# A change to a kernel

A Trainium2 kernel in raw Bass. Each change is traced through the code before it is run; then its result is given, and at the end why.

## The inputs

From the reference program:

~~~python
D_MODEL = 1024
BATCH = 1
SEQ = 512
DEPTH = 2
N_A_LAYERS = DEPTH // 2
N_B_LAYERS = DEPTH - N_A_LAYERS
CONV_WIDTH = 31
N_HEADS = 16
HEAD_DIM = D_MODEL // N_HEADS
D_FF = 4 * D_MODEL
D_PLE = 256
Q_BLOCK = 128
EPS = 1e-6
NEG_BIG = -1e30
DEPTH_2 = 1
LRU_WIDTH = 512
LRU_HEADS = 8
LRU_HEAD_DIM = LRU_WIDTH // LRU_HEADS
LRU_CONV = 4
LRU_C = 8.0
MOBA_HEADS = 8
MOBA_HEAD_DIM = 64
MOBA_WIDTH = MOBA_HEADS * MOBA_HEAD_DIM
MOBA_BLOCK = 256
MOBA_TOPK = 3
MOBA_Q_CHUNK = 16
MEM_LEN = 256
XATTN_HEADS = 4
XATTN_HEAD_DIM = 128
XATTN_WIDTH = XATTN_HEADS * XATTN_HEAD_DIM
N_BRANCH = 3
IN_COLS = 2 * LRU_WIDTH + 3 * MOBA_WIDTH + XATTN_WIDTH + N_BRANCH * D_MODEL
D_FF_2 = 3 * D_MODEL
FFN_CONV = 3
NORM_EPS = 1e-6
_drawn_inputs = setup_inputs
def setup_inputs(seed=0):
    out = dict(first_inputs(seed))
    for name, value in second_inputs(seed + 1).items():
        if name != "x":
            out[name + "_2"] = value
    return out
def setup_inputs(seed=0):
    import zlib
    import numpy as np
    out = dict(_drawn_inputs(seed))
    spreads = {}
    factors = {'mix_norm': 2.74,
     'conv_b_pw1': 5.219,
     'conv_b_dw': 2.767,
     'conv_ln_b': 5.596,
     'kv_norm': 4.45,
     'ple_norm': 8.0,
     'mix_norm_gain_2': 3.655,
     'lru_b_a_2': 29.157,
     'lru_b_x_2': 8.0,
     'mem_norm_gain_2': 8.0,
     'ffn_norm_gain_2': 10.471,
     'ffn_conv_b_2': 29.439,
     'final_norm_gain_2': 22.872,
     'lru_conv_b_2': 3.156}
    for name, (base, spread) in spreads.items():
        noise = np.random.default_rng([zlib.crc32(name.encode()), seed]).standard_normal(out[name].shape)
        drawn = base * np.exp(spread * noise) if base else spread * noise
        out[name] = __import__('jax').numpy.asarray(drawn.astype(out[name].dtype))
    for name, factor in factors.items():
        out[name] = (out[name] * factor).astype(out[name].dtype)
    return out
~~~

## The kernel

This version passes the check below. Parts that the changes do not touch are left out, as marked.

~~~python
from contextlib import ExitStack
import concourse.bass as bass
from concourse import mybir
F32 = mybir.dt.float32
F32R = mybir.dt.float32r
BF16 = mybir.dt.bfloat16
ALU = mybir.AluOpType
ACT = mybir.ActivationFunctionType
AX = mybir.AxisListType
P = 128
S = 512
D = 1024
KB = D // P
QB = S // P
# ... lines 15 to 20 left out
EPS = 1e-6
MEM = 256
HALF = 512
NEG = -1e30
# ... lines 25 to 30 stand in the diff
    ("b_pw2", 8), ("kv", 8), ("ffn0", 8), ("ffn1", 8), ("ple0", 8), ("ple1", 8), ("final1", 8),
    ("mix2", 8), ("lru_w", 16), ("lru_b", 4), ("lru_ba", 4), ("lru_bx", 4), ("lam", 4), ("memg", 8),
    ("ffn2", 8), ("cw", 24 * 3), ("cb", 24), ("final2", 8), ("slope", 8), ("b_f", 1),
]
# ... lines 35 to 39 left out
class Pos:
    def __init__(self, const, step=0, i=0):
        self.const, self.step, self.i = const, step, i
    def at(self, d=0):
        return self.const + d + self.step * self.i
    def slot(self, ring, d=0):
        return (self.const + d) % ring
    def turns(self, ring, d=0):
        assert self.step % ring == 0
        return (self.const + d) // ring + (self.step // ring) * self.i
    def plus(self, d):
        return Pos(self.const + d, self.step, self.i)
# ... lines 52 to 58 left out
def build(nc, hbm, out):
# ... lines 60 to 62 left out
        at = {"slab": led.take("slab", slabs), "blk": led.take("blk", blks)}
# ... lines 64 to 81 left out
    gv = phase(slabs=8, blks=16, rows=0)
    fox = phase(split=8, step=64, unit=8)
# ... lines 84 to 88 left out
    xat = phase(split=4, step=16, unit=4)
# ... lines 90 to 98 left out
    mob = phase(split=4, step=32, unit=4)
# ... lines 100 to 104 left out
    with ExitStack() as ctx:
        def sb(name, shape, dt=F32, where=ctx):
            return where.enter_context(nc.sbuf_tensor(name, shape, dt))
        def sem(name):
            return ctx.enter_context(nc.semaphore(name))
# ... lines 110 to 112 left out
        kT = sb("kT", [P, KB, S])
        sb("rest_of_b", [P, KB, S])
        a_hi, a_lo = sb("a_hi", [P, KB, S], F32R), sb("a_lo", [P, KB, S], F32R)
        A, B = (a_hi, a_lo), (b_hi, b_lo)
# ... lines 117 to 121 left out
        ident, identb, tri = sb("ident", [P, P]), sb("identb", [P, P], BF16), sb("tri", [P, P], BF16)
        T = sb("T", [P, 4, S])
        U = sb("U", [P, 2, S])
        acc_sq, sqb = sb("acc_sq", [P, S]), sb("sqb", [P, 2, S])
        rstd, var = sb("rstd", [P, S]), sb("var", [P, S])
        mkv = sb("mkv", [P, 4 * S])
# ... lines 128 to 134 stand in the diff
        with ExitStack() as la:
            u_pad = sb("u_pad", [P, KB, TAPS - 1 + S], F32, la)
            pool_sum = sb("pool_sum", [P, 2, S], F32, la)
            mem_raw = sb("mem_raw", [P, KB, MEM], F32, la)
            p_raw0 = sb("p_raw0", [P, 2, S], F32, la)
            p_hi0, p_lo0 = sb("p_hi0", [P, 2, S], F32R, la), sb("p_lo0", [P, 2, S], F32R, la)
        with ExitStack() as lb:
            v_s, qT = sb("v_s", [P, QB, D], F32, lb), sb("qT", [P, KB, S], F32, lb)
# ... lines 143 to 150 left out
        with ExitStack() as lc:
# ... lines 152 to 159 left out
            with ExitStack() as c3:
                qm, vm = sb("qm", [P, 4, S], F32, c3), sb("vm", [P, QB, HALF], F32, c3)
# ... lines 162 to 165 left out
        km = mkv[:, :].rearrange("p (c s) -> p c s", c=4)
# ... lines 167 to 169 left out
        prob, probT = T, (U[:, 1, :], acc_sq)
        o_sb = U[:, 0, :].rearrange("p (t n) -> p t n", t=QB)
        qs = sqb
# ... lines 173 to 175 left out
        CONV_OPS = 2 * (TAPS - POOL_TAPS + 1)
        gp = ctx.enter_context(nc.psum_tensor("gp", [P, 4, S], F32))
        ms = ctx.enter_context(nc.psum_tensor("ms", [P, 4, S], F32))
# ... lines 179 to 183 left out
        hi_done, lo_done = sem("hi_done"), sem("lo_done")
# ... lines 185 to 209 left out
        scored, biased, exped, transposed, pt_copied, pv_done, o_done, ot_done, sum_inv = (
            sem("scored"), sem("biased"), sem("exped"), sem("transposed"), sem("pt_copied"), sem("pv_done"),
            sem("o_done"), sem("ot_done"), sem("sum_inv"))
# ... lines 213 to 223 left out
        def f32(ap):
            return ap.bitcast(F32)
        def part(pos, d=0):
            r = rows_of[pos.const + d]
            assert not pos.step or rows_of[pos.const + d + pos.step] == r
            i = pos.slot(4, d)
            q, n = i % 2, SLAB // r // 2 if r else PART
# ... lines 231 to 236 stand in the diff
            def slab(pos, first):
                s = pos.slot(2)
                if not first:
                    q.wait_ge(w_lo_done, Pos(2 * pos.const, 2 * pos.step, pos.i).at(-2))
# ... lines 241 to 268 left out
            def fox_bias(j, hh, first):
                if not first:
                    q.wait_ge(biased, 8 * j - 8 + 4 * (hh + 1))
                q.dma_start(fbias[:, hh], negc_row(2 * j + hh)).then_inc(bias_ready[hh], 16)
# ... lines 273 to 281 left out
            q.wait_ge(lo_done, fox["split"] + 8)
            q.dma_start(p_raw1[:], hbm["p"][1]).then_inc(p_ready, 16)
            slabs(wo["slab"] // 2 + 3, br[2]["slab"] // 2 + 3)
            for t, name in ((wga, "w_a"), (wgx, "w_x")):
                q.wait_ge(wg_zero, 2)
                for hh in range(2):
                    q.dma_start(t[64 * hh:64 * hh + 64, :, 64 * hh:64 * hh + 64],
                                hbm[name][:, hh].rearrange("j i o -> i j o")).then_inc(wg_ready, 16)
# ... lines 290 to 296 left out
        def _(g):
            g.memset(ident[:], 0.0).then_inc(const_ready, 1)
            g.memset(identb[:], 0.0).then_inc(const_ready, 1)
            g.memset(tri[:], 0.0).then_inc(const_ready, 1)
# ... lines 301 to 308 left out
            def slab(pos):
                src, at = part(pos)
                g.wait_ge(w_hi_done, pos.at(1))
                g.tensor_tensor(at(w_lo), src, f32(at(w_hi)), ALU.subtract).then_inc(w_lo_done, 1)
# ... lines 313 to 326 left out
            def copies(q_of, at, n, base, next_slab, bias=None):
                def one(j, first):
                    for hh in range(2):
                        lo, hi = 64 * hh, 64 * hh + 64
                        if not first:
                            g.wait_ge(scored, at["step"] + 8 * j - 8 + 4 * (hh + 1))
                        if not (first and hh == 0):
                            g.wait_ge(q_copied, base + 2 * j + hh)
                            if bias:
                                g.wait_ge(mb_ready, 2 * j + hh)
                        g.tensor_copy(qs[lo:hi, hh], q_of(lo, hi, j)).then_inc(q_copied, 1)
                        if bias:
                            if not first:
                                g.wait_ge(biased, at["step"] + 8 * j - 8 + 4 * (hh + 1))
                            g.wait_ge(q_copied, base + 2 * j + hh + 1)
                            bias(j, hh)
                g.wait_ge(w_lo_done, next_slab)
                g.memset(qs[:, 0], 0.0).then_inc(q_zero, 1)
                g.memset(qs[:, 1], 0.0).then_inc(q_zero, 1)
# ... lines 346 to 413 left out
        def wait_evac(eng, pos, c):
            eng.wait_ge(evac[pos.slot(4, c)], pos.turns(4, c) + 1)
        @block.tensor
        def _(pe):
# ... lines 418 to 426 left out
            def slab_ws(sp_, bp, x, k0=0, kk=8, n=S, ready=None, hook=None):
# ... lines 428 to 430 left out
                for c in range(cc):
                    b = free_bank(bp, c)
                    for k in range(kk):
                        if ready is not None and c == 0:
                            pe.wait_ge(lo_done, ready.at(k + 1))
# ... lines 436 to 465 left out
            def stat(at, src_ready):
                pe.wait_ge(acc_done, src_ready)
                pe.matmul(ms[:, 0, :], inv_d[:], acc_sq[:], start=True, stop=True).then_inc(stat_done, 1)
# ... lines 469 to 493 left out
            for k in range(8):
                pe.wait_ge(csq_done, k + 1)
                pe.matmul(ms[:, 2, :], inv_d[:], sqb[:, k % 2], start=(k == 0), stop=(k == 7)).then_inc(cvar_done, 1)
            slab_xs(Pos(memkv["slab"] + 6), Pos(memkv["blk"] + 6), B, 2)
            gemm(pw2, B, ready=ln["split"])
            def ffn_layer(l, X, H_):
# ... lines 500 to 502 left out
                with pe.Fori(0, 3) as i:
                    for s in range(16):
                        down = s < 8
                        slab_ws(Pos(f["slab"] + 8 + s, 16, i), Pos(f["blk"] + 8 + s, 16, i),
                                H_ if down else X, ready=Pos(f["split"], 8, i) if s == 0 else None)
# ... lines 508 to 511 left out
                else:
                    pe.wait_ge(lo_done, p_split[l]["split"] + 1)
                for s in range(2):
                    slab_ws(Pos(proj[l]["slab"] + s), Pos(proj[l]["blk"] + 4 * s), (p_hi[l], p_lo[l]), kk=2)
                gemm(gate[l], X, ready=f["split"] + 32, hook=lambda: stat(gate[l], f["acc"] + 7))
            ffn_layer(0, A, B)
# ... lines 518 to 520 left out
            gemm(gq, B, ready=gate[0]["split"], hook=kv_stats)
            pe.wait_ge(lo_done, kvsplit["split"] + 8)
            pe.wait_ge(wf_split, 1)
            for k in range(8):
                m = three(ms[:, 2, :], wf_hi[:, k], wf_lo[:, k], a_hi[:, k], a_lo[:, k], k == 0, k == 7)
            m.then_inc(f_stat, 1)
            gemm(gk, A)
# ... lines 528 to 536 stand in the diff
                        pe.wait_ge(pt_copied, pos.at(s - 1))
                    for kb in range(n_of[s % per]):
                        m = pe.transpose(ms[:, 2 + s % 2, kb * P:kb * P + P], prob[:, s % 4, kb * P:kb * P + P], ident[:])
                    m.then_inc(transposed, 1)
# ... lines 541 to 555 stand in the diff
                    pe.wait_ge(o_done, pos.at(per))
# ... lines 557 to 576 stand in the diff
                if looped:
                    with pe.Fori(1, n) as j:
                        unit(Pos(t0, per, j), j, False)
                else:
# ... lines 581 to 590 stand in the diff
            def head_scores(keys):
                def scores(j, s):
# ... lines 593 to 600 stand in the diff
                    if isinstance(j, int):
                        return t[:, kb, j * P + 64 * (s // 4):j * P + 64 * (s // 4) + 64]
                    return t[:, kb, bass.ds(j * P + 64 * (s // 4), 64)]
                return v_of
            def wait_copies(base):
                def before(j, s):
# ... lines 607 to 613 stand in the diff
                stat(gqx, gate[1]["acc"] + 7)
                pe.wait_ge(fin_acc, 7)
                pe.matmul(ms[:, 2, :], inv_d[:], acc_fin, start=True, stop=True).then_inc(stat_done, 1)
                for n, sums in enumerate((acc_sq[:], acc_fin)):
                    for t in range(QB):
                        m = pe.matmul(ms[:, 1, QB * n + t:QB * n + t + 1], sums[:, t * P:t * P + P], inv_d[:, 0:1],
                                      start=True, stop=True, skip_group_check=True)
                m.then_inc(col_stat, 1)
            gemm(gqx, A, n_slabs=4, ready=fin["split"], hook=c_stats)
            for c in range(4):
# ... lines 624 to 630 stand in the diff
                    sl, bl = at["slab"] + 6 * half, at["blk"] + 8 * half
                    for s in range(4):
                        slab_ws(Pos(sl + s), Pos(bl + s), A)
                    pe.wait_ge(lo_done, ysplit + kn)
                    for s in range(2):
                        slab_ws(Pos(sl + 4 + s), Pos(bl + 4 + 2 * s), B, k0=k0, kk=4)
            branch(2, 4, xat["split"], 4)
            gemm(gxg, A)
            pe.wait_ge(wg_ready, 64)
            for j, (at, s) in enumerate(((gqm, 0), (gqm, 1), (gkm, 0), (gkm, 1))):
# ... lines 641 to 643 left out
                pe.matmul(ms[:, 0, :], wga[:, j], xc[:, j], start=True, stop=True).then_inc(l_gate, 1)
                pe.matmul(ms[:, 1, :], wgx[:, j], xc[:, j], start=True, stop=True).then_inc(l_gate, 1)
                for c in range(2):
                    slab_ws(Pos(at["slab"] + 2 * s + c), Pos(at["blk"] + 2 * s + c), A)
            for s in range(2):
                slab_xs(Pos(gvm["slab"] + 2 * s), Pos(gvm["blk"] + 4 * s), A, 4)
# ... lines 650 to 656 stand in the diff
            src = wout
            gemm(f, B, n_slabs=16, ready=src["split"], hook=lambda: stat(f, src["acc"] + 7))
            with pe.Fori(0, 2) as i:
                for s in range(24):
                    slab_ws(Pos(f["slab"] + 16 + s, 24, i), Pos(f["blk"] + 16 + s, 24, i),
                            A if s < 8 else B, ready=Pos(f["split"], 8, i) if s == 0 else None)
            for s in range(8):
                slab_ws(Pos(f["slab"] + 64 + s), Pos(f["blk"] + 64 + s), A, ready=Pos(f["split"] + 16) if s == 0 else None)
            stat(None, f["acc"] + 7)
        @block.scalar
        def _(act):
            def next_w(sp_, bp):
                if not sp_.step and sp_.const + AHEAD >= NS:
# ... lines 670 to 675 left out
                act.activation(at(w_hi), src, ACT.Copy).then_inc(w_hi_done, 1)
            def next_of(at, s, bs=None):
                next_w(Pos(at["slab"] + s), Pos(at["blk"] + (s if bs is None else bs)))
            def square(c, at):
                if c >= 3:
                    act.wait_ge(acc_done, at["acc"] + c - 2)
                dst = acc_sq[:] if c == 0 else sqb[:, c % 2]
                act.activation(dst, h[:, c], ACT.Square).then_inc(sq_done, 1)
            def prep(c, X, gain, at, ready):
                ready()
                square(c, at)
                act.activation(X[0][:, c], h[:, c], ACT.Copy, scale=col(gain, c)).then_inc(hi_done, 1)
# ... lines 688 to 694 left out
            for s in range(2):
                src, at = part(Pos(s))
                act.activation(at(w_hi), src, ACT.Copy).then_inc(w_hi_done, 1)
            act.wait_ge(par_ready, 16)
            for c in range(8):
                prep(c, A, "mix0", x0, lambda: act.wait_ge(x_ready[c // 2], 16))
            act.wait_ge(raw_ready[1], 16)
            src, at = part(Pos(2))
            act.activation(at(w_hi), src, ACT.Copy).then_inc(w_hi_done, 1)
# ... lines 704 to 707 left out
            def pw1_gates(bp, pcol):
                for s in range(2):
                    wait_evac(act, bp, 2 * s + 1)
                    act.activation(T[:, 2 * s + 1], T[:, 2 * s + 1], ACT.Sigmoid, bias=pcol("b_g1", s, 0)).then_inc(sg_done, 1)
# ... lines 712 to 737 left out
            def memory_rstd():
                act.wait_ge(mvar_done, 1)
                act.activation(U[:, 0, 0:MEM], var[:, 0:MEM], ACT.Sqrt).then_inc(mrstd_done, 1)
# ... lines 741 to 745 left out
            act.activation(b_hi[:, :, 0:MEM], mem_raw[:], ACT.Copy).then_inc(mp_hi, 1)
            act.wait_ge(p_ready, 16)
            act.activation(p_hi0[:], p_raw0[:], ACT.Copy).then_inc(mp_hi, 1)
# ... lines 749 to 754 left out
            for c in range(4):
                bp = Pos(memkv["blk"])
                wait_blk(act, bp, c)
                act.activation(mk[:, c, :], gp[:, bp.slot(4, c), 0:MEM], ACT.Copy).then_inc(evac[bp.slot(4, c)], 1)
            def memory_values(s):
                for t in range(2):
                    bp = Pos(memkv["blk"] + 4 + 2 * s)
                    wait_blk(act, bp, t)
                    act.activation(mv[:, t, 256 * s:256 * s + 256], gp[:, bp.slot(4, t), 0:256], ACT.Copy).then_inc(evac[bp.slot(4, t)], 1)
# ... lines 764 to 776 left out
            for k in range(8):
                act.wait_ge(normed, k + 1)
                if k >= 2:
                    act.wait_ge(lo_done, ln["split"] + k - 1)
                act.activation(U[:, k % 2], big[:, k], ACT.Silu, bias=col("ln_b", k), scale=col("ln_g", k)).then_inc(silu_done, 1)
                act.wait_ge(silu_done, k + 1)
                act.activation(b_hi[:, k], U[:, k % 2], ACT.Copy).then_inc(hi_done, 1)
            def add_and_prep(at, X, gain, split_at=None, bp0=None):
                for k in range(8):
                    next_of(at, k)
                    prep(k, X, gain, at, lambda: wait_evac(act, Pos(at["blk"]), k))
            add_and_prep(pw2, A, "ffn0")
            def up_hi(f, sp_, bp, fu, H_, k):
                next_w(sp_, bp)
                act.wait_ge(full, fu.at(k + 1))
                act.activation(H_[0][:, k], U[:, k % 2], ACT.Copy).then_inc(hi_done, 1)
            def last_norm_parts(c):
# ... lines 794 to 797 left out
                dst = acc_fin if c == 0 else U[:, c % 2]
                act.activation(dst, h[:, c], ACT.Square, scale=col("final1", c)).then_inc(fin_sq, 1)
                act.activation(a_hi[:, c], h[:, c], ACT.Copy, scale=fin_gain[:, c:c + 1]).then_inc(hi_done, 1)
            def ffn_layer(l, X, H_):
# ... lines 802 to 812 left out
                for k in range(8):
                    next_of(f, 56 + k)
                    prep(k, X, "ple%d" % l, f, lambda: wait_evac(act, Pos(f["blk"] + 56), k))
                for c in range(8):
# ... lines 817 to 820 left out
                    act.activation(bigs[l][:, c], gp[:, bp.slot(4, c)], ACT.Copy).then_inc(evac[bp.slot(4, c)], 1)
# ... lines 822 to 836 left out
            ffn_layer(0, A, B)
            act.wait_ge(blk_done, gate[0]["blk"] + 8)
            for s in range(8):
# ... lines 840 to 843 left out
                for k in range(2 * s, min(2 * s + 2, 8)):
                    act.activation(a_hi[:, k], h[:, k], ACT.Copy, scale=col("kv", k)).then_inc(hi_done, 1)
                if s == 4:
                    act.wait_ge(wf_ready, 16)
                    act.wait_ge(wf_zero, 2)
                    act.activation(wf_hi[:, :, 0:16], wf[:], ACT.Copy).then_inc(wf_hi_done, 1)
            for s in range(8):
                next_of(gk, s)
                if s == 0:
                    act.wait_ge(f_v, 2)
                    act.activation(T[0:16, 2], T[0:16, 1], ACT.Exp, scale=-1.0).then_inc(f_exp, 1)
# ... lines 855 to 866 stand in the diff
                    act.wait_ge(transposed, pos.at(s + 1))
                    if not fresh:
                        act.wait_ge(pv_done, pos.at(s - 1))
                    act.activation(probT[s % 2][:, 0:w], ms[:, 2 + s % 2, 0:w], ACT.Copy).then_inc(pt_copied, 1)
# ... lines 871 to 885 stand in the diff
                if looped:
                    with act.Fori(1, n) as j:
                        unit(Pos(t0, per, j), j, False)
# ... lines 889 to 903 stand in the diff
            act.wait_ge(sp_chain, 1)
            act.activation(sp[:, 1], sp[:, 0], ACT.Exp, scale=-1.0).then_inc(sp_e, 1)
            ffn_layer(1, B, A)
# ... lines 907 to 910 left out
                    act.activation(rstd[:], T[:, 1], ACT.Sqrt).then_inc(rstd_done, 1)
                    finish_col(1)
                    act.activation(var[:], var[:], ACT.Sqrt).then_inc(rstd_done, 1)
# ... lines 914 to 920 stand in the diff
                    bp = Pos(at["blk"] + 8 * half)
                    for s in range(6):
                        next_of(at, 6 * half + s, 8 * half + (s if s < 4 else 2 * s - 4))
# ... lines 924 to 932 left out
            def lru_hi(j):
                act.wait_ge(l_y, j + 1)
                act.activation(b_hi[:, j], U[:, 0], ACT.Copy).then_inc(hi_done, 1)
            for j, (at, s) in enumerate(((gqm, 0), (gqm, 1), (gkm, 0), (gkm, 1))):
# ... lines 937 to 940 left out
                for r, b in ((0, "lru_ba"), (1, "lru_bx")):
                    act.wait_ge(l_gate, 2 * j + r + 1)
                    act.activation(T[:, r], ms[:, r], ACT.Sigmoid, bias=col(b, j)).then_inc(l_act, 1)
# ... lines 944 to 950 left out
            next_of(gvm, 0, 0)
            lru_hi(3)
            next_of(gvm, 1, 4)
# ... lines 954 to 960 stand in the diff
                act.activation(a_hi[:, k], merged[:, k], ACT.Copy).then_inc(hi_done, 1)
            add_and_prep(wout, B, "ffn2")
            f = ffn2
            def gu(sp_, bp, gl, fu, k):
# ... lines 965 to 970 left out
                bias = col("cb", k) if not gl.step else par[:, bass.ds(COL["cb"] + 8 + k + 8 * i, 1)]
                act.activation(T[:, k % 2], T[:, k % 2], ACT.Gelu_apprx_tanh, bias=bias).then_inc(gelu_done, 1)
                act.wait_ge(full, fu.at(k + 1))
                act.activation(a_hi[:, k], U[:, k % 2], ACT.Copy).then_inc(hi_done, 1)
# ... lines 975 to 987 left out
        def _(v):
            def tt(o, a, b, op):
                return v.tensor_tensor(o, a, b, op)
            def stt(o, a, s, b, op0, op1):
                return v.scalar_tensor_tensor(o, a, s, b, op0, op1)
            def low(at, n, o, full_ap, hi):
                v.wait_ge(hi_done, at + n + 1)
                tt(o, full_ap, f32(hi), ALU.subtract).then_inc(lo_done, 1)
            def low_h(at, k, X, gain):
                v.wait_ge(hi_done, at["split"] + k + 1)
                stt(X[1][:, k], h[:, k], col(gain, k), f32(X[0][:, k]), ALU.mult, ALU.subtract).then_inc(lo_done, 1)
            def add_square(at, k):
# ... lines 1000 to 1004 left out
                tt(acc_sq[:], acc_sq[:], sqb[:, k % 2], ALU.add).then_inc(acc_done, 1)
            def prep(at, k, X, gain, soff=0):
                v.wait_ge(hi_done, at["split"] + soff + k + 1)
                stt(X[1][:, k], h[:, k], col(gain, k), f32(X[0][:, k]), ALU.mult, ALU.subtract).then_inc(lo_done, 1)
                add_square(at, k)
            def finish_var(at):
                v.wait_ge(eps_done, at["norm"] + 1)
                v.reciprocal(var[:], var[:]).then_inc(var_done, 1)
            def norm(at):
# ... lines 1014 to 1016 left out
                v.tensor_scalar(var[:], ms[:, 0], EPS, None, ALU.add).then_inc(eps_done, 1)
                finish_var(at)
            def norm_col(n):
                v.wait_ge(col_stat, n + 1)
                v.tensor_scalar(colv[:], ms[:, 1, 0:QB], EPS, None, ALU.add).then_inc(col_eps, 1)
                v.wait_ge(col_eps, n + 1)
                v.reciprocal(colv[:], colv[:]).then_inc(col_var, 1)
            def scaled(o, bp, c):
                wait_blk(v, bp, c)
                b = bp.slot(4, c)
                tt(o, gp[:, b], rstd[:], ALU.mult).then_inc(evac[b], 1)
            v.wait_ge(par_ready, 16)
            tt(fin_gain[:], col("final1", 0, KB), col("mix2", 0, KB), ALU.mult).then_inc(fin_gain_done, 1)
# ... lines 1030 to 1037 left out
            def pair_u(bp, i, pcol):
                for s in range(2):
                    v.wait_ge(sg_done, 2 * i + s + 1)
                    wait_evac(v, bp, 2 * s)
                    stt(u_of(2 * i + s, TAPS - 1), T[:, 2 * s], pcol("b_a1", s, 0), T[:, 2 * s + 1], ALU.add, ALU.mult).then_inc(u_done, 1)
            def conv(i, pcol, between=None):
                c0 = CONV_OPS * i
                for n in range(TAPS - POOL_TAPS):
                    for s in range(2):
                        t = POOL_TAPS + n
                        src, sum_ = u_of(2 * i + s, t), ms[:, 3 * s]
                        if n == 0:
                            v.wait_ge(u_done, 2 * i + s + 1)
                            if not isinstance(i, int) or i:
                                v.wait_ge(conv_done, c0)
                            m = v.tensor_scalar(sum_, src, pcol("w_dw", s, 8 * t), None, ALU.mult)
                        else:
                            v.wait_ge(conv_done, c0 + 2 * n + s - 1)
# ... lines 1056 to 1059 left out
                for s in range(2):
                    v.wait_ge(conv_done, c0 + CONV_OPS - 3 + s)
                    v.wait_ge(pool_conv, 2 * (POOL_TAPS - 1) * i + 2 * POOL_TAPS - 3 + s)
                    tt(u_of(2 * i + s, TAPS - 1), ms[:, 3 * s], pool_sum[:, s], ALU.add).then_inc(conv_done, 1)
# ... lines 1064 to 1073 left out
            def first_pair(n):
                next_pair(0, n)
                if n == 1:
                    v.wait_ge(mstat_done, 1)
                    v.tensor_scalar(var[:, 0:MEM], ms[:, 1, 0:MEM], EPS, None, ALU.add).then_inc(meps_done, 1)
# ... lines 1079 to 1116 left out
            def low_hid(spl, H_, k):
                v.wait_ge(hi_done, spl.at(k + 1))
                tt(H_[1][:, k], U[:, k % 2], f32(H_[0][:, k]), ALU.subtract).then_inc(lo_done, 1)
            def add_h(bp, k):
                wait_blk(v, bp, k)
                b = bp.slot(4, k)
                tt(h[:, k], gp[:, b], h[:, k], ALU.add).then_inc(evac[b], 1)
            def ffn_layer(l, X, H_):
# ... lines 1125 to 1147 left out
                for c in range(9):
                    if c < 7:
                        scaled(T[:, (c + 1) % 2], bp, c + 1)
                    if c < 8:
                        v.wait_ge(sg_done, g["sg"] + c + 1)
                        tt(T[:, 2 + c % 2], T[:, c % 2], bigs[l][:, c], ALU.mult).then_inc(gm_done, 1)
                        v.wait_ge(gm_done, g["gm"] + c + 1)
                        tt(h[:, c], h[:, c], T[:, 2 + c % 2], ALU.add).then_inc(hg_done, 1)
                    if c >= 1:
                        if l == 0:
                            prep(g, c - 1, B, "mix1")
                        else:
                            add_square(g, c - 1)
                            k = c - 1
                            v.wait_ge(hi_done, fin["split"] + k + 1)
                            stt(a_lo[:, k], h[:, k], fin_gain[:, k:k + 1], f32(a_hi[:, k]), ALU.mult, ALU.subtract).then_inc(lo_done, 1)
                            if k >= 1:
# ... lines 1165 to 1167 left out
                                tt(acc_fin, acc_fin, U[:, k % 2], ALU.add).then_inc(fin_acc, 1)
# ... lines 1169 to 1172 left out
            for k in range(8):
# ... lines 1174 to 1176 left out
                stt(qT[:, k], gp[:, b], 0.125, rstd[:], ALU.mult, ALU.mult).then_inc(evac[b], 1)
# ... lines 1178 to 1180 left out
                if k == 5:
                    v.wait_ge(wf_hi_done, 1)
                    tt(wf_lo[:, :, 0:16], wf[:], f32(wf_hi[:, :, 0:16]), ALU.subtract).then_inc(wf_split, 1)
# ... lines 1184 to 1203 left out
            def log1p_series(z, z2, pl, lk):
# ... lines 1205 to 1207 left out
                lk(stt(pl, pl, 1.0, z, ALU.add, ALU.mult))
            for k in range(8):
                scaled(kT[:, k], Pos(gk["blk"]), k)
                if k == 0:
                    v.wait_ge(f_stat, 1)
                    link(tt(f_, ms[R, 2], rstd[R], ALU.mult))
                    v.tensor_scalar(f_, f_, par[R, COL["b_f"]:COL["b_f"] + 1], None, ALU.add).then_inc(f_v, 1)
# ... lines 1215 to 1221 left out
                if k == 5:
                    link(v.tensor_scalar(f_, f_, 0.0, None, ALU.min))
                    link(stt(pl, pl, 2.0, f_, ALU.mult, ALU.subtract))
                    link(v.memset(z2, 1.0))
# ... lines 1226 to 1233 stand in the diff
                        v.wait_ge(transposed, pos.at(s - 3))
                    bias(j, s).then_inc(biased, 1)
                def N_(pos, j, s):
# ... lines 1237 to 1261 stand in the diff
                if looped:
                    with v.Fori(1, n) as j:
                        unit(Pos(t0, per, j), j, False)
# ... lines 1265 to 1271 stand in the diff
                def bias(j, s):
                    hh, qb = s // 4, s % 4
                    if qb == 0:
# ... lines 1275 to 1286 stand in the diff
                if k >= 1:
                    prep(wo, k - 1, B, "ffn1")
            low(p_split[1]["split"], 0, p_lo1[:], p_raw1[:], p_hi1[:])
# ... lines 1290 to 1300 left out
            link_sp(stt(sp[:, 6], sp[:, 4], 2.0, sp[:, 6], ALU.mult, ALU.add))
            link_sp(v.tensor_scalar(sp[:, 7], sp[:, 6], 4.0, None, ALU.mult))
            assert chain_sp[0] == SP_OPS
            ffn_layer(1, B, A)
            v.wait_ge(stat_done, fin["stat"] + 1)
            v.wait_ge(rstd_done, gate[1]["norm"])
            v.tensor_scalar(var[:], ms[:, 0], EPS, None, ALU.add).then_inc(eps_done, 1)
            finish_var(gate[1])
            v.wait_ge(var_done, gate[1]["norm"] + 1)
            tt(T[:, 1], ms[:, 2], var[:], ALU.mult).then_inc(fin_chain, 1)
            v.wait_ge(fin_chain, 1)
            v.tensor_scalar(T[:, 1], T[:, 1], EPS, None, ALU.add).then_inc(eps_done, 1)
            v.wait_ge(eps_done, fin["norm"] + 1)
            v.reciprocal(T[:, 1], T[:, 1]).then_inc(fin_chain, 1)
            v.wait_ge(fin_chain, 2)
            tt(T[:, 1], T[:, 1], var[:], ALU.mult).then_inc(var_done, 1)
            v.wait_ge(col_stat, 2)
            v.tensor_scalar(colv[:], ms[:, 1, 0:QB], EPS, None, ALU.add).then_inc(col_eps, 1)
            v.wait_ge(col_eps, 2)
            v.reciprocal(colv[:], colv[:]).then_inc(fin_chain, 1)
            v.wait_ge(fin_chain, 3)
            tt(colv2[:], ms[:, 1, QB:2 * QB], colv[:], ALU.mult).then_inc(fin_chain, 1)
            v.wait_ge(fin_chain, 4)
            v.tensor_scalar(colv2[:], colv2[:], EPS, None, ALU.add).then_inc(fin_chain, 1)
            v.wait_ge(fin_chain, 5)
            v.reciprocal(colv2[:], colv2[:]).then_inc(fin_chain, 1)
            v.wait_ge(fin_chain, 6)
            tt(colv[:], colv[:], colv2[:], ALU.mult).then_inc(col_var, 1)
            v.wait_ge(rstd_done, fin["norm"])
            for k in range(4):
                bp = Pos(gqx["blk"])
                wait_blk(v, bp, k)
# ... lines 1333 to 1339 stand in the diff
                    bp = Pos(at["blk"] + 8 * half)
                    if n != 2 and half:
                        v.wait_ge(gm_done, at["gm"] + 4)
                    for c in range(4):
                        scaled(T[:, c], bp, c)
                    for c in range(4):
# ... lines 1346 to 1348 left out
                        if n == 2:
                            tt(m, gp[:, b], T[:, c], ALU.mult).then_inc(evac[b], 1)
                        else:
                            tt(T[:, c], gp[:, b], T[:, c], ALU.mult).then_inc(evac[b], 1)
                            wait_evac(v, bp, 4 + c)
                            tt(m, m, T[:, c], ALU.add).then_inc(gm_done, 1)
            v.wait_ge(lo_done, fin["split"] + 8)
# ... lines 1356 to 1378 left out
            for j in range(4):
                v.wait_ge(l_act, 4 * j + 3)
                if j:
                    v.wait_ge(lo_done, lru["split"] + j)
# ... lines 1383 to 1389 left out
                link_l(v.tensor_tensor_scan(U[:, 1], T[:, 0], T[:, 3], 0.0, ALU.mult, ALU.add))
                v.wait_ge(gelu_done, j + 1)
                tt(U[:, 0], U[:, 1], ga[:, j], ALU.mult).then_inc(l_y, 1)
                if j == 0:
                    v.wait_ge(xa_c, 16)
                for k in range(2 * (j % 2), 2 * (j % 2) + 2):
                    if j < 2:
# ... lines 1397 to 1399 left out
                        stt(qm[:, k], gp[:, b], 0.125, rstd[:], ALU.mult, ALU.mult).then_inc(evac[b], 1)
                    else:
                        scaled(km[:, k], Pos(gkm["blk"]), k)
                low(lru["split"], j, b_lo[:, j], U[:, 0], b_hi[:, j])
            v.wait_ge(lo_done, lru["split"] + 4)
            v.wait_ge(col_done, 2)
            v_blocks(gvm, vm, 2)
            branch(0)
# ... lines 1408 to 1414 stand in the diff
            v.wait_ge(h_done, 8)
            for k in range(9):
                if k < 8:
                    add_h(Pos(wout["blk"]), k)
                if k >= 1:
                    prep(wout, k - 1, B, "ffn2")
# ... lines 1421 to 1424 left out
            def gu(bp, gl, ge, spl, k, w_of):
# ... lines 1426 to 1429 left out
                for t in range(1, 3):
                    v.wait_ge(g_chain, gl.at(3 * k + t))
                    stt(T[:, g], gpad[:, g, t:t + S], w_of(k, t), T[:, g], ALU.mult, ALU.add).then_inc(g_chain, 1)
# ... lines 1433 to 1435 left out
                tt(U[:, g], T[:, 2 + g], T[:, g], ALU.mult).then_inc(full, 1)
# ... lines 1437 to 1464 left out
    def plain(w, c0=0, c1=None, rows=8):
        per = 16 // rows
# ... lines 1467 to 1548 left out
~~~

## The check

Each version is built for the chip and then run in the instruction-level simulator with its race detector on. The run must end, and the outputs must be finite and agree with the reference within bounds. A version can fail by a data race, a semaphore race, a deadlock, NaN or inf, wrong values, a read of memory that it has not written, or a refusal by the build. The simulator fills memory that was never written with NaN and refuses most reads of bytes that still belong to an earlier tile.

## Change 1, to the kernel above

~~~diff
--- before.py
+++ after.py
@@ -25,6 +25,7 @@
 MID_TAP, GATE_TAP = 3, 7
 OUT_TAP, U_TAP = 14, 17
 TURN = 4
+STATS = 8
 ATANH = [1.0 / (2 * k + 1) for k in range(1, 9)]
 PARAM_BLOCKS = [
     ("mix0", 8), ("mix1", 8), ("b_a1", 8), ("b_g1", 8), ("w_dw", 8 * TAPS), ("b_dw", 8), ("ln_g", 8), ("ln_b", 8),
@@ -128,7 +129,7 @@
         mk = mkv[:, 0:4 * MEM].rearrange("p (c s) -> p c s", c=4)
         mv = mkv[:, 4 * MEM:].rearrange("p (t n) -> p t n", t=2)
         rcol, colv = sb("rcol", [P, QB]), sb("colv", [P, QB])
-        nmax, rsum, rinv = sb("nmax", [P, 4]), sb("rsum", [P, 4]), sb("rinv", [P, 4])
+        nmax, rsum, rinv = sb("nmax", [P, STATS]), sb("rsum", [P, STATS]), sb("rinv", [P, STATS])
         sp = sb("sp", [P, 8, 4])
         slope_of = sb("slope_of", [P, 2])
         fin_gain, colv2 = sb("fin_gain", [P, KB]), sb("colv2", [P, QB])
@@ -231,6 +232,10 @@
             src = raw[:, i // 2].rearrange("p (k c) -> p k c", k=r or 2)
             src = src[:, q:q + 1] if not r else src[:, :, q * n:q * n + n]
             return src, lambda ring: ring[:, pos.slot(RING, d)].rearrange("p (k c) -> p k c", k=r or 1)
+        def scores_of(s):
+            return (ms[:, 0], ms[:, 1], gp[:, 2], gp[:, 3])[s % 4]
+        def out_of(s):
+            return gp[:, 0, P * (s % 2):P * (s % 2) + P]
         block = ctx.enter_context(nc.Block())
         @block.sync
         def _(q):
@@ -528,9 +533,9 @@
             with pe.Fori(0, 2) as i:
                 for s in range(2):
                     slab_xs(Pos(gv["slab"] + 2 * s, 4, i), Pos(gv["blk"] + 4 * s, 8, i), A, 4)
-            def attention(at, n, s_read, n_of, scores, v_of, vw, before_unit, looped):
+            def attention(at, n, s_read, n_of, scores, v_of, vw, before_unit, looped, lag, ring):
                 t0, per = at["step"], len(n_of)
-                turn = min(TURN, per - 1)
+                turn = min(TURN - 2 + lag, per - 1)
                 def T_(pos, s):
                     pe.wait_ge(exped, pos.at(s + 1))
                     if pos.const + s - t0 >= 2 or pos.step:
@@ -541,15 +546,15 @@
                 def S_(pos, j, s, first):
                     if before_unit:
                         before_unit(j, s)
-                    if not (first and s < 2):
-                        pe.wait_ge(s_read, pos.at(s - 1))
+                    if not (first and s < ring):
+                        pe.wait_ge(s_read, pos.at(s - ring + 1))
                     scores(j, s).then_inc(scored, 1)
                 def V_(pos, j, s):
                     pe.wait_ge(pt_copied, pos.at(s + 1))
                     if pos.const + s - t0 >= 2 or pos.step:
                         pe.wait_ge(o_done, pos.at(s - 1))
                     for kb in range(n_of[s % per]):
-                        m = pe.matmul(gp[:, s % 2, 0:vw], probT[s % 2][:, kb * P:kb * P + P], v_of(j, s % per, kb),
+                        m = pe.matmul(out_of(s)[:, 0:vw], probT[s % 2][:, kb * P:kb * P + P], v_of(j, s % per, kb),
                                       start=(kb == 0), stop=(kb == n_of[s % per] - 1))
                     m.then_inc(pv_done, 1)
                 def O_(pos, j, up):
@@ -557,20 +562,20 @@
                     if not isinstance(j, int) or j > 0:
                         pe.wait_ge(lo_done, up)
                     for t in range(QB):
-                        m = pe.transpose(gp[:, 2, t * P:t * P + P], o_sb[:, t, :], ident[:])
+                        m = pe.transpose(gp[:, 1, t * P:t * P + P], o_sb[:, t, :], ident[:])
                     m.then_inc(ot_done, 1)
                 def unit(pos, j, first):
                     prev = Pos(pos.const - per, pos.step, pos.i)
                     for s in range(per):
                         S_(pos, j, s, first)
-                        if s >= 2:
-                            T_(pos, s - 2)
+                        if s >= lag:
+                            T_(pos, s - lag)
                         elif not first:
-                            T_(prev, per - 2 + s)
-                        if s >= 3:
-                            V_(pos, j, s - 3)
+                            T_(prev, per - lag + s)
+                        if s >= lag + 1:
+                            V_(pos, j, s - lag - 1)
                         elif not first:
-                            V_(prev, j - 1, per - 3 + s)
+                            V_(prev, j - 1, per - lag - 1 + s)
                         if s == turn and not first:
                             O_(prev, j - 1, at["split"] + j - 1)
                 unit(Pos(t0), 0, True)
@@ -581,10 +586,9 @@
                     for j in range(1, n):
                         unit(Pos(t0 + per * j), j, False)
                 end = Pos(t0 + per * (n - 1))
-                T_(end, per - 2)
-                V_(end, n - 1, per - 3)
-                T_(end, per - 1)
-                V_(end, n - 1, per - 2)
+                for s in range(per - lag, per):
+                    T_(end, s)
+                    V_(end, n - 1, s - 1)
                 V_(end, n - 1, per - 1)
                 O_(end, n - 1, at["split"] + n - 1)
                 pe.wait_ge(lo_done, at["split"] + n)
@@ -593,8 +597,9 @@
                     hh, qb = s // 4, s % 4
                     w = (qb + 1) * P
                     k = keys[:, j, 0:w] if isinstance(j, int) else keys[:, bass.ds(j, 1), 0:w].rearrange("p a s -> p (a s)")
-                    pe.matmul(ms[:, s % 2, 0:w], qs[:, hh, qb * P:qb * P + P], k, start=True, stop=False)
-                    return pe.matmul(ms[:, s % 2, qb * P:w], identb[:], tri[:], start=False, stop=True)
+                    o = scores_of(s)
+                    pe.matmul(o[:, 0:w], qs[:, hh, qb * P:qb * P + P], k, start=True, stop=False)
+                    return pe.matmul(o[:, qb * P:w], identb[:], tri[:], start=False, stop=True)
                 return scores
             def head_v(t):
                 def v_of(j, s, kb):
@@ -607,7 +612,9 @@
                     if s in (0, 4):
                         pe.wait_ge(q_copied, base + 2 * j + s // 4 + 1)
                 return before
-            attention(fox, 8, biased, [1, 2, 3, 4] * 2, head_scores(kT), head_v(v_s), 64, wait_copies(0), True)
+            for c in range(4):
+                wait_evac(pe, Pos(gv["blk"] + 12), c)
+            attention(fox, 8, biased, [1, 2, 3, 4] * 2, head_scores(kT), head_v(v_s), 64, wait_copies(0), True, 3, 4)
             gemm(wo, A, ready=fox["split"])
             ffn_layer(1, B, A)
             def c_stats():
@@ -624,7 +631,7 @@
                 wait_evac(pe, Pos(gqx["blk"]), c)
             def x_scores(j, s):
                 return pe.matmul(ms[:, s % 2, 0:MEM], qx[:, j, s * P:s * P + P], mk[:, j, :], start=True, stop=True)
-            attention(xat, 4, exped, [2] * 4, x_scores, lambda j, s, kb: mv[:, kb, j * P:j * P + P], P, None, False)
+            attention(xat, 4, exped, [2] * 4, x_scores, lambda j, s, kb: mv[:, kb, j * P:j * P + P], P, None, False, 2, 2)
             def branch(n, k0, ysplit, kn):
                 at = br[n]
                 for half in range(2):
@@ -650,7 +657,7 @@
             branch(0, 0, lru["split"], 4)
             for c in range(4):
                 wait_evac(pe, Pos(br[0]["blk"] + 12), c)
-            attention(mob, 4, biased, [1, 2, 3, 4] * 2, head_scores(km), head_v(vm), 64, wait_copies(16), True)
+            attention(mob, 4, biased, [1, 2, 3, 4] * 2, head_scores(km), head_v(vm), 64, wait_copies(16), True, 3, 4)
             branch(1, 4, mob["split"], 4)
             gemm(wout, A, ready=mrg["split"])
             f = ffn2
@@ -855,12 +862,12 @@
             for s in range(4):
                 next_of(gv, 2 * s, 4 * s)
                 next_of(gv, 2 * s + 1, 4 * s + 4)
-            def attention(at, X, k0, n, per, looped, exp, pt_w):
-                t0, turn = at["step"], min(TURN, per - 1)
+            def attention(at, X, k0, n, per, looped, exp, pt_w, lag, stats):
+                t0, turn = at["step"], min(TURN - 2 + lag, per - 1)
                 def E_(pos, s, fresh):
                     act.wait_ge(biased, pos.at(s + 1))
                     if not fresh:
-                        act.wait_ge(o_done, pos.at(s - 3))
+                        act.wait_ge(o_done, pos.at(s - stats + 1))
                     exp(s).then_inc(exped, 1)
                 def C_(pos, s, fresh):
                     w = pt_w[s % per]
@@ -871,15 +878,15 @@
                 def H_(j):
                     act.wait_ge(ot_done, at["unit"] + j + 1)
                     dst = X[0][:, k0 + j] if isinstance(j, int) else X[0][:, bass.ds(k0 + j, 1)].rearrange("p a s -> p (a s)")
-                    act.activation(dst, gp[:, 2], ACT.Copy).then_inc(hi_done, 1)
+                    act.activation(dst, gp[:, 1], ACT.Copy).then_inc(hi_done, 1)
                 def unit(pos, j, first):
                     prev = Pos(pos.const - per, pos.step, pos.i)
                     for s in range(per):
-                        if s >= 2:
-                            C_(pos, s - 2, first and s - 2 < 2)
+                        if s >= lag:
+                            C_(pos, s - lag, first and s - lag < 2)
                         elif not first:
-                            C_(prev, per - 2 + s, False)
-                        E_(pos, s, first and s < 4)
+                            C_(prev, per - lag + s, False)
+                        E_(pos, s, first and s < stats)
                         if s == turn and not first:
                             H_(j - 1)
                 unit(Pos(t0), 0, True)
@@ -889,15 +896,15 @@
                 else:
                     for j in range(1, n):
                         unit(Pos(t0 + per * j), j, False)
-                for s in range(per - 2, per):
+                for s in range(per - lag, per):
                     C_(Pos(t0 + per * (n - 1)), s, False)
                 H_(n - 1)
             def head_exp(s):
                 w = (s % 4 + 1) * P
                 return act.activation(prob[:, s % 4, 0:w], prob[:, s % 4, 0:w], ACT.Exp, scale=-1.0,
-                                      bias=nmax[:, s % 4:s % 4 + 1], accum_out=rsum[:, s % 4:s % 4 + 1])
+                                      bias=nmax[:, s:s + 1], accum_out=rsum[:, s:s + 1])
             causal = [P, 2 * P, 3 * P, 4 * P] * 2
-            attention(fox, A, 0, 8, 8, True, head_exp, causal)
+            attention(fox, A, 0, 8, 8, True, head_exp, causal, 3, STATS)
             add_and_prep(wo, B, "ffn1")
             act.wait_ge(p_ready, 32)
             act.activation(p_hi1[:], p_raw1[:], ACT.Copy).then_inc(hi_done, 1)
@@ -914,7 +921,7 @@
             def x_exp(s):
                 return act.activation(prob[:, s % 4, 0:MEM], ms[:, s % 2, 0:MEM], ACT.Exp,
                                       bias=nmax[:, s % 4:s % 4 + 1], accum_out=rsum[:, s % 4:s % 4 + 1])
-            attention(xat, B, 4, 4, 4, False, x_exp, [MEM] * 4)
+            attention(xat, B, 4, 4, 4, False, x_exp, [MEM] * 4, 2, 4)
             def branch(n):
                 at = br[n]
                 for half in range(2):
@@ -954,7 +961,7 @@
             next_of(gvm, 2, 4)
             next_of(gvm, 3, 8)
             branch(0)
-            attention(mob, B, 4, 4, 8, True, head_exp, causal)
+            attention(mob, B, 4, 4, 8, True, head_exp, causal, 3, STATS)
             branch(1)
             for k in range(8):
                 act.wait_ge(gm_done, br[1]["gm"] + 8)
@@ -1226,8 +1233,9 @@
                     v.tensor_tensor_scan(z, z2, pl, 0.0, ALU.mult, ALU.add).then_inc(f_v, 1)
             v.wait_ge(col_done, 1)
             v_blocks(gv, v_s, 4)
-            def attention(at, X, k0, n, per, looped, bias, ow, qb_of, col_of):
-                t0, turn = at["step"], min(TURN, per - 1)
+            def attention(at, X, k0, n, per, looped, bias, ow, qb_of, col_of, lag, stats):
+                t0, turn = at["step"], min(TURN - 2 + lag, per - 1)
+                back = lag + 2
                 def B_(pos, j, s, fresh):
                     v.wait_ge(scored, pos.at(s + 1))
                     if not fresh:
@@ -1237,25 +1245,26 @@
                     if s == 0 and not (isinstance(j, int) and j == 0):
                         v.wait_ge(ot_done, at["unit"] + j)
                     v.wait_ge(exped, pos.at(s + 1))
-                    v.reciprocal(rinv[:, s % 4:s % 4 + 1], rsum[:, s % 4:s % 4 + 1]).then_inc(sum_inv, 1)
+                    r = s % stats
+                    v.reciprocal(rinv[:, r:r + 1], rsum[:, r:r + 1]).then_inc(sum_inv, 1)
                     v.wait_ge(sum_inv, pos.at(s + 1))
                     v.wait_ge(pv_done, pos.at(s + 1))
                     c0 = col_of(s)
-                    v.tensor_scalar(o_sb[:, qb_of(s), c0:c0 + ow], gp[:, s % 2, 0:ow], rinv[:, s % 4:s % 4 + 1], None,
+                    v.tensor_scalar(o_sb[:, qb_of(s), c0:c0 + ow], out_of(s)[:, 0:ow], rinv[:, r:r + 1], None,
                                     ALU.mult).then_inc(o_done, 1)
                 def L_(j):
                     v.wait_ge(hi_done, at["split"] + j + 1)
                     at_ = (lambda t: t[:, k0 + j]) if isinstance(j, int) else (
                         lambda t: t[:, bass.ds(k0 + j, 1)].rearrange("p a s -> p (a s)"))
-                    tt(at_(X[1]), gp[:, 2], f32(at_(X[0])), ALU.subtract).then_inc(lo_done, 1)
+                    tt(at_(X[1]), gp[:, 1], f32(at_(X[0])), ALU.subtract).then_inc(lo_done, 1)
                 def unit(pos, j, first):
                     prev = Pos(pos.const - per, pos.step, pos.i)
                     for s in range(per):
                         B_(pos, j, s, first and s < 4)
-                        if s >= 4:
-                            N_(pos, j, s - 4)
+                        if s >= back:
+                            N_(pos, j, s - back)
                         elif not first:
-                            N_(prev, j - 1, per - 4 + s)
+                            N_(prev, j - 1, per - back + s)
                         if s == min(turn + 1, per - 1) and not first:
                             L_(j - 1)
                 unit(Pos(t0), 0, True)
@@ -1265,7 +1274,7 @@
                 else:
                     for j in range(1, n):
                         unit(Pos(t0 + per * j), j, False)
-                for s in range(per - 4, per):
+                for s in range(per - back, per):
                     N_(Pos(t0 + per * (n - 1)), n - 1, s)
                 L_(n - 1)
             def head_bias(b_of, ready):
@@ -1275,12 +1284,12 @@
                         ready(j, hh)
                     w = (qb + 1) * P
                     v.sem_inc(step_open, 1)
-                    return v.tensor_tensor_reduce(prob[:, s % 4, 0:w], ms[:, s % 2, 0:w], b_of(hh, qb, w), -1.0, 3e38,
-                                                  ALU.add, ALU.min, nmax[:, s % 4:s % 4 + 1])
+                    return v.tensor_tensor_reduce(prob[:, s % 4, 0:w], scores_of(s)[:, 0:w], b_of(hh, qb, w), -1.0, 3e38,
+                                                  ALU.add, ALU.min, nmax[:, s:s + 1])
                 return bias
             attention(fox, A, 0, 8, 8, True,
                       head_bias(lambda hh, qb, w: fbias[:, hh, 0:w], lambda j, hh: v.wait_ge(bias_ready[hh], 16 * (j + 1))),
-                      64, lambda s: s % 4, lambda s: 64 * (s // 4))
+                      64, lambda s: s % 4, lambda s: 64 * (s // 4), 3, STATS)
             for k in range(9):
                 if k < 8:
                     add_h(Pos(wo["blk"]), k)
@@ -1333,7 +1342,7 @@
                 stt(qx[:, k], gp[:, bp.slot(4, k)], float(P) ** -0.5, rstd[:], ALU.mult, ALU.mult).then_inc(evac[bp.slot(4, k)], 1)
             def x_max(j, s):
                 return v.tensor_reduce(nmax[:, s % 4:s % 4 + 1], ms[:, s % 2, 0:MEM], AX.X, ALU.max, negate=True)
-            attention(xat, B, 4, 4, 4, False, x_max, P, lambda s: s, lambda s: 0)
+            attention(xat, B, 4, 4, 4, False, x_max, P, lambda s: s, lambda s: 0, 2, 4)
             def branch(n, last=False):
                 at = br[n]
                 for half in range(2):
@@ -1408,7 +1417,7 @@
             attention(mob, B, 4, 4, 8, True,
                       head_bias(lambda hh, qb, w: mbias[:, hh, 3 * P - qb * P:3 * P - qb * P + w],
                                 lambda j, hh: v.wait_ge(mb_ready, 2 * j + hh + 1)),
-                      64, lambda s: s % 4, lambda s: 64 * (s // 4))
+                      64, lambda s: s % 4, lambda s: 64 * (s // 4), 3, STATS)
             branch(1)
             for k in range(8):
                 low(mrg["split"], k, a_lo[:, k], merged[:, k], a_hi[:, k])
~~~

### Trace

1. Hunks in order.
 - `STATS = 8`; `nmax`, `rsum`, `rinv` grow from 4 to 8 columns (48 bytes per partition in all).
 - New `scores_of(s)`: ms0, ms1, gp2, gp3 by `s % 4`. New `out_of(s)`: gp bank 0, columns 0..127 or 128..255 by parity.
 - PE `attention`: `lag`, `ring`; score wait by ring; P·V output to `out_of(s)`; output transpose from gp2 to gp1; tail loop.
 - `head_scores` writes `scores_of(s)`; four `wait_evac` before fox; fox and mob take lag 3, ring 4; xat takes 2, 2.
 - ACT: `o_done` wait by `stats`; `H_` reads gp1; `head_exp` uses column s.
 - DVE: `back = lag + 2`; `rinv[r]`; `N_` reads `out_of(s)`; `L_` reads gp1; `head_bias` reads `scores_of(s)`, writes nmax column s.

2. Score ring. `S_` waits `biased >= pos.at(s - ring + 1)`. For global step g this is g-3, so B of g-4, the last reader of the same bank, has finished. Step 4 waits for 1 (B of step 0); step 12 waits for 9 (B of step 8). Steps 0 to 3 take no such wait. For gp2 and gp3 the earlier contents are gv's last four blocks (blk+12 to blk+15, of `blks=16`), and the new `wait_evac(pe, Pos(gv["blk"] + 12), c)` covers all four banks. Mob keeps its own wait on br[0] blk+12. Closed.

3. Prob ring. B of step g writes `prob[:, g % 4]` and waits `transposed >= g - 3`, so T of g-4 has read it. T of g-4 is issued on PE after S of g-1 under lag 3, before S of g. B of g needs S of g anyway, so no cycle arises. Closed.

4. Statistics. E of g writes rsum column g % 8; the wait `o_done >= g - 7` means N of g-8 is done. On nmax, B of g waits for T of g-4, which itself waited for `exped`, so E of g-8 has read the column. The rinv column written in N of g was last read by N of g-8, earlier on the DVE, with its `o_done` implied through `exped` of g (E of g waited for it). `head_exp` and `head_bias` receive s in 0..7, within the widened tiles. Xat uses `s % 4` with stats 4 in all three places. Closed.

5. Does the deeper lag deadlock? At PE trip s the order is S(s), T(s-3), V(s-4). DVE has B(s), N(s-5); ACT has C(s-3), E(s). T(s-3) needs E(s-3), an earlier trip. V(s-4) needs C(s-4) from ACT trip s-1, and `o_done` of N(s-6) from DVE trip s-1, whose B(s-1) needs S(s-1). C(s-3) needs T(s-3) and V(s-5). N(s-5) needs V(s-5) from PE trip s-1. Every dependency goes to an earlier trip or to an earlier item of the same trip. No cycle.

6. Unit end. `turn = min(4 - 2 + 3, 7) = 5`. O of the previous unit waits for eight `o_done`; DVE issues N(prev, 7) at s = 4 (8-5+4 = 7). At s = 5 DVE runs B(5), then N(0), which waits for `ot_done`; PE issues O at s = 5 after V(1). V(1) waits only for `o_done` of the previous unit's last step. ACT at s = 5 does E(5), then H. L is at s = 6, after B(6); S(6) follows O on PE and does not need L. O waits `lo_done` for the L before it, so gp1 is not overwritten early. The final tails give T/V 5..7 and N 3..7, each step once. For xat lag 2 reproduces the earlier tail: T2, V1, T3, V2, V3. Closed.

7. The gp1 move: O writes it on PE, H reads after `ot_done`, L reads after `hi_done`, and the next O waits `lo_done`. No P·V output uses bank 1 any more. Closed.

8. The bank 0 move. Before, V wrote `gp[:, s % 2, 0:vw]`: successive steps lay in different banks. Now both parities lie in bank 0, at bytes 0 and 512 of its 2 KiB. Does an accumulation group disturb its neighbour? Groups run one after another on PE, so a `start` clears bits only after the other group has ended, and data stays. The values are safe on that count.

9. Can PE write bank 0 while DVE reads it? V of g waits `o_done >= pos.at(s - 1)`, that is g-1: N of steps up to g-2 are done. N of g-1, which reads the other half of bank 0 through `out_of(s)[:, 0:ow]`, is not covered. With g = 5: V(5) waits `o_done >= 4` (N 0..3). N(4) waits `pv_done >= 5`, met when V(4) ends, and nothing from V(5).
 PE trip 9 (second unit, s = 1) issues S(9), T(6), V(5); DVE trip 9 issues B(9), N(4). N(4) comes after B(9), which waits `scored` of S(9); V(5) comes after S(9) and T(6).

10. Is there another path ordering N(4) before V(5)? V(5) waits `pt_copied >= 6`: C(5) on ACT waits T(5) and `pv_done >= 4`. C(5) follows E(7) on the ACT queue, whose `o_done` wait is `fresh` in the first unit. T(6) waits `exped >= 7` and C(4). None includes N(4). In the other direction N(4) waits V(4) only, and its reciprocal waits `exped >= 5`. So V(5)'s writes of bank 0 columns 128..191 and N(4)'s read of columns 0..63 are unordered, and both become ready just after S(9).

11. Do disjoint columns excuse this? The Trainium skill's page "PSUM — Partial Sum Buffer" says that a TensorE write and a VectorE access in one bank and 32-partition quadrant collide even at disjoint columns, and that semaphores must guard by bank and quadrant, not by address. Both accesses here span all 128 partitions. The two-deep ring was sound with two banks; with halves of one bank the same wait is one step too weak.
 Xat has the same shape with lag 2: V(g) after S(g+3), N(g-1) after B(g+3), with 128-column halves.

12. Legality: B has one PSUM input and the SBUF bias; matmul outputs stay at most 512 columns inside a bank; `nmax[:, s:s + 1]` and `rsum` are SBUF. No build refusal shows.

13. Weighing: slot counts, waits and the unit hand-over hold. The one fault is the unordered PE write and DVE read of gp bank 0, met first in fox. It needs the checker to watch PSUM by bank; byte ranges alone do not overlap, which leaves some room for a pass. The forecast is a race by PSUM bank conflict.

Verdict before the run: it fails with a data race (chance of passing: 30 in 100).

### Result

The version failed with a data race.

~~~text
PsumBankConflict: PSUM bank conflict (core 0): DVE READ(gp) and the earlier PE WRITE(gp) both use PSUM bank 0, partitions 0-31, and nothing orders them: the earlier instruction is PE instruction #3389 and engine DVE is only synchronized with PE instructions through #3384.
Prior Instruction I-3569 :  PE Matmult out=[dt.float32@gp_set+128:[[2048, 128], [1, 64]]] in=[dt.float32@v_s_set+1024:[[4096, 128], [1, 64]], dt.float32@acc_sq_set+128:[[512, 128], [1, 128]]] start_tensor_calc=False stop_tensor_calc=True tile_size=(128, 128) tile_position=(0, 0)  update:S[pv_done]++1
Current Instruction I-13016 : DVE TensorScalarPtr wait:S[pv_done]>=1 out=[dt.float32@U_set:[[1024, 128], [1, 64]]] in=[dt.float32@gp_set:[[2048, 128], [1, 64]], dt.float32@rinv_set:[[8, 128], [1, 1]]] op0=AluOpType.mult reverse0=False op1=AluOpType.bypass reverse1=False apply_transpose=False is_tensor_scalar_addr=False is_scalar_tensor_tensor=False is_tensor_tensor_scan=False negate_second_output=False  update:S[o_done]++1
~~~

## Trying a fix

Steps 9 to 11 found it. The message's pair is V(1), PE #3389 at gp+128, against N(0), the DVE read waiting pv_done>=1. V must wait for N of g-1, from step 1 on; O must then precede V, because N(0) waits for ot_done.

~~~diff
--- before.py
+++ after.py
@@ -552,6 +552,6 @@
                 def V_(pos, j, s):
                     pe.wait_ge(pt_copied, pos.at(s + 1))
-                    if pos.const + s - t0 >= 2 or pos.step:
-                        pe.wait_ge(o_done, pos.at(s - 1))
+                    if pos.const + s - t0 >= 1 or pos.step:
+                        pe.wait_ge(o_done, pos.at(s))
                     for kb in range(n_of[s % per]):
                         m = pe.matmul(out_of(s)[:, 0:vw], probT[s % 2][:, kb * P:kb * P + P], v_of(j, s % per, kb),
@@ -573,10 +573,10 @@
                         elif not first:
                             T_(prev, per - lag + s)
+                        if s == turn and not first:
+                            O_(prev, j - 1, at["split"] + j - 1)
                         if s >= lag + 1:
                             V_(pos, j, s - lag - 1)
                         elif not first:
                             V_(prev, j - 1, per - lag - 1 + s)
-                        if s == turn and not first:
-                            O_(prev, j - 1, at["split"] + j - 1)
                 unit(Pos(t0), 0, True)
                 if looped:
~~~

V(g) now starts after N(g-1), and N(g) still waits for V(g), so bank 0 accesses alternate in fox, xat and mob. The new risk is deadlock. At trip 5 O needs N(prev, 7) from DVE trip 4, then N(0) can run and V(1) follows. In xat, O and V(0) at trip 3 both need N(prev, 3), whose V came at trip 2. A hidden fault in the moved banks remains possible. Chance of passing: 85 in 100.

The patched version failed with a data race.

~~~text
RaceCondition: Single-core race (core 0)
WRITE(T) without proper synchronization with prior op READ(T) which is DVE instruction #1226, but this WRITE is only synchronized with DVE instructions through #1225.
Prior Instruction I-14063 : DVE TensorTensor wait:S[evacuated3]>=73 out=[dt.float32@merged_set+3584:[[4096, 128], [1, 512]]] in=[dt.float32@merged_set+3584:[[4096, 128], [1, 512]], dt.float32@T_set+1536:[[2048, 128], [1, 512]]] op=AluOpType.add  update:S[gated]++1
[cut]
~~~

### A second try, on top of the first

The first fault is gone; one it hid shows. DVE #1226 adds T at 1536, which is T[:, 3], into merged at 3584, chunk 7: the last add of branch(0). The writer's line is cut; likely it is mob's B(3), writing prob[:, 3], an alias of T[:, 3]. PE's `wait_evac` on br[0] blk + 12 covers the multiply before that add, likely #1225. Formerly S(3) also waited for `biased` of B(1), which follows the add. The change's `s < ring` with ring 4 drops that wait, so `scored` no longer carries it. DVE must wait for all eight gm_done of branch(0). A wait before mob keeps the ring of four; the printed +4 and +8 gm_done waits support the count.

~~~diff
--- before.py
+++ after.py
@@ -1415,4 +1415,5 @@
             v_blocks(gvm, vm, 2)
             branch(0)
+            v.wait_ge(gm_done, br[0]["gm"] + 8)
             attention(mob, B, 4, 4, 8, True,
                       head_bias(lambda hh, qb, w: mbias[:, hh, 3 * P - qb * P:3 * P - qb * P + w],
~~~

The new wait names the eighth add of branch(0), so every earlier read of T has finished before mob's first B. It waits only for increments already issued on the same queue, so it adds no cycle, and the next gm_done increment follows it. Fox appears to have passed with the same lag. What remains is a wrong count in the left-out ledger, or a later hazard in mob or branch(1). Chance of passing: 86 in 100.

The patched version passed the check.

The run confirms both waits and the earlier O for fox, xat and mob in the simulator; no chip was used. The patches cure both faults and keep the longer lag and the four-bank score ring. They give up the overlap of V(g) with N(g-1). The second try's writer, the numbering of #1225 and the `gm_done` count rested in part on text not shown; the pass fits them. Fox's first steps lost the same `biased` wait, yet the check found nothing there.

## Why change 1 failed

The deciding rule, from the message and the PSUM skill page, is by bank and quadrant. Before the change `gp[:, s % 2]` protected the pair by using two banks. Where the accesses overlap on a chip, the page gives `PSUM_COLLISION` and mostly wrong reads.

For the second fault, whose writer is inferred to be mob's B(3) because its line is cut, the check asks for a semaphore path from the earlier DVE read of T to the DVE write; it did not take queue order for one. The two-deep score ring supplied that path by chance, through `biased` and then `scored`.

The trace in hindsight. Steps 8 to 11 decided the first fault: bank 0 shared, the wait one step too weak, the skill page's rule by bank and quadrant. The example pair V(5) and N(4) is sound; the reported pair comes earlier, where `V_` had no `o_done` wait at all.

Step 2 checked the deeper ring only for the score banks. The score wait it relaxes also ordered DVE's first mob write of `prob[:, 3]` after branch(0)'s last read of T, and step 3 did not look at the first unit.

Step 6: "T/V 5..7" is false: the tail with lag 3 runs T 5..7 but V 4..7. Step 6: "V(1) waits only for `o_done`" is false: it also waits `pt_copied` at `pos.at(2)`.

The first result settles the doubt in step 13: the checker does watch PSUM by bank. "The one fault" in step 13 is false: there were two, so its statement that the waits hold is false as well. The exposure in xat (step 11) was never reported by a run; the patched version closes it through the same `V_`.

To carry over. When a change packs a double-buffered PSUM output into halves of one bank, check whether the existing ring wait still orders each TensorE write after the VectorE read of the other half, because the conflict is by bank and quadrant. When a ring is deepened, also check what else the dropped first waits were ordering.
